# A change to a kernel

A Trainium2 kernel in raw Bass. Each change is traced through the code before it is run; then its result is given, and at the end why.

## The inputs

From the reference program:

~~~python
D_MODEL = 1024
BATCH = 1
SEQ = 256
DEPTH = 2
GRID_W = 64
MIX_W = D_MODEL
EPS = 1e-6
D_RNN = MIX_W
RNN_BLOCKS = 4
RNN_BW = D_RNN // RNN_BLOCKS
CONV_A_W = 4
CONV_A_LEFT = 2
LRU_C = 8.0
N_HEADS = 8
N_KV = 2
HEAD_DIM = MIX_W // N_HEADS
GROUP = N_HEADS // N_KV
ROPE_THETA = 10000.0
Q_BLOCK = 128
D_CONV = MIX_W
CONV_C_W = 3
CONV_C_LEFT = 1
N_BRANCH = 3
IN_SIZES = (D_RNN, D_RNN,
            N_HEADS * HEAD_DIM, N_KV * HEAD_DIM, N_KV * HEAD_DIM, N_HEADS * HEAD_DIM,
            D_CONV, D_CONV, D_CONV, D_CONV,
            N_BRANCH * D_MODEL)
N_IN = sum(IN_SIZES)
kernel_name = "hybrid_rglru_gqa_shortconv_encoder"
_drawn_inputs = setup_inputs
def setup_inputs(seed: int = 0) -> dict:
    key = jax.random.key(seed)
    ks = jax.random.split(key, 20)
    f32 = jnp.float32
    nrm = lambda k, shp, s: jax.random.normal(k, shp, f32) * s
    a8 = jax.random.uniform(ks[12], (DEPTH, 2, D_RNN), f32, minval=0.9, maxval=0.999)
    a = a8 ** (1.0 / LRU_C)
    lam = jnp.log(a) - jnp.log1p(-a)
    return {
        "x": nrm(ks[0], (BATCH, SEQ, D_MODEL), 1.0),
        "c": nrm(ks[1], (BATCH, D_MODEL), 1.0),
        "w_ada": nrm(ks[2], (DEPTH, D_MODEL, 3 * D_MODEL), 0.5 * D_MODEL ** -0.5),
        "b_ada": nrm(ks[3], (DEPTH, 3 * D_MODEL), 0.01),
        "norm_g": 1.0 + nrm(ks[4], (DEPTH, D_MODEL), 0.02),
        "w_in": nrm(ks[5], (DEPTH, D_MODEL, N_IN), D_MODEL ** -0.5),
        "conv_a_w": nrm(ks[6], (DEPTH, CONV_A_W, D_RNN), CONV_A_W ** -0.5),
        "conv_a_b": nrm(ks[7], (DEPTH, D_RNN), 0.01),
        "w_rg": nrm(ks[8], (DEPTH, 2, RNN_BLOCKS, RNN_BW, RNN_BW), RNN_BW ** -0.5),
        "b_rg": nrm(ks[9], (DEPTH, 2, D_RNN), 0.01),
        "w_ig": nrm(ks[10], (DEPTH, 2, RNN_BLOCKS, RNN_BW, RNN_BW), RNN_BW ** -0.5),
        "b_ig": nrm(ks[11], (DEPTH, 2, D_RNN), 0.01),
        "lru_lam": lam,
        "q_norm_g": 1.0 + nrm(ks[13], (DEPTH, HEAD_DIM), 0.02),
        "k_norm_g": 1.0 + nrm(ks[14], (DEPTH, HEAD_DIM), 0.02),
        "conv_c_w": nrm(ks[15], (DEPTH, CONV_C_W, D_CONV), CONV_C_W ** -0.5),
        "w_branch": nrm(ks[16], (DEPTH, N_BRANCH, MIX_W, D_MODEL), MIX_W ** -0.5),
        "w_out": nrm(ks[17], (DEPTH, D_MODEL, D_MODEL), D_MODEL ** -0.5),
    }
def setup_inputs(seed=0):
    import zlib
    import numpy as np
    out = dict(_drawn_inputs(seed))
    spreads = {}
    factors = {'conv_a_b': 3.445, 'b_rg': 51.629, 'b_ig': 8.0, 'q_norm_g': 8.0, 'k_norm_g': 8.0}
    for name, (base, spread) in spreads.items():
        noise = np.random.default_rng([zlib.crc32(name.encode()), seed]).standard_normal(out[name].shape)
        drawn = base * np.exp(spread * noise) if base else spread * noise
        out[name] = __import__('jax').numpy.asarray(drawn.astype(out[name].dtype))
    for name, factor in factors.items():
        out[name] = (out[name] * factor).astype(out[name].dtype)
    return out
~~~

## The kernel

This version passes the check below. Parts that the changes do not touch are left out, as marked.

~~~python
from contextlib import ExitStack
import numpy as np
import concourse.bass as bass
from concourse import mybir
F32 = mybir.dt.float32
F32R = mybir.dt.float32r
ALU = mybir.AluOpType
ACT = mybir.ActivationFunctionType
AX_X = mybir.AxisListType.X
D = 1024
SEQ = 256
DEPTH = 2
P = 128
CT = D // P
PAIRS = CT // 2
ST = SEQ // P
N_HEADS, N_KV, HD = 8, 2, 128
# ... lines 18 to 21 left out
EPS = 1e-6
# ... lines 23 to 25 left out
SCALE = float(HD) ** -0.5
SIZES = dict(xa=D, ga=D, q=D, k=N_KV * HD, v=N_KV * HD, gb=D, xc=D, bc=D, cc=D, gc=D, mg=N_BRANCH * D)
COLUMN = {}
# ... lines 29 to 37 left out
         + [("mg", 2 * BR_B), ("mg", 2 * BR_B + 1), ("br", 2 * BR_B), ("br", 2 * BR_B + 1), ("out", 0), ("out", 1)])
NU = len(UNITS)
# ... lines 40 to 48 stand in the diff
    for u in range(NU):
        plan.append(("unit", u))
        if u in ADA_AFTER and not (last and ADA_AFTER[u] < 4):
# ... lines 52 to 55 left out
def raw_plan(plan):
    count, slot_of, ready = [0] * RAW_SLOTS, {}, {}
    for pos, what in enumerate(plan):
        slot_of[what] = pos % RAW_SLOTS
        count[pos % RAW_SLOTS] += 16 * load_dmas(what)
        ready[what] = count[pos % RAW_SLOTS]
    return slot_of, ready, count
PLAN = {last: load_plan(last) for last in (False, True)}
# ... lines 64 to 70 stand in the diff
_b = 0
for _u, (_name, _) in enumerate(UNITS):
# ... lines 73 to 76 left out
PARAMS = dict(norm_g=8, b_ada=24, conv_a_w=32, conv_a_b=8, b_rg=16, b_ig=16, lru_lam=16, conv_c_w=24,
              q_norm_g=1, k_norm_g=1, c=8)
COL = {}
for _name in PARAMS:
    COL[_name] = sum(PARAMS[m] for m in list(PARAMS)[:list(PARAMS).index(_name)])
N_ROWS = sum(PARAMS.values())
COL["pos8"] = N_ROWS
# ... lines 84 to 95 stand in the diff
def trunk_program(nc, w_ada, w_in, w_rg, w_ig, w_branch, w_out, x, params, consts, out):
    w_in_v = w_in.rearrange("l (t p) n -> l p t n", p=P)
    w_ada_v = w_ada.rearrange("l (t p) n -> l p t n", p=P)
# ... lines 99 to 102 left out
    with ExitStack() as ctx:
        def sb(name, shape, dt=F32):
            return ctx.enter_context(nc.sbuf_tensor(name, shape, dt))
# ... lines 106 to 108 left out
        def sem(name, per_layer=0, ahead=False, starts=0):
            s = ctx.enter_context(nc.semaphore(name))
            gain[id(s)] = (per_layer, per_layer if ahead else starts)
            return s
        def at(s, l, n):
            per_layer, start = gain[id(s)]
            return l * per_layer + (start + n)
        raw = sb("raw", [P, RAW_SLOTS, 8 * 512])
        w_hi = sb("w_hi", [P, 4, 8 * P], F32R)
        w_lo = sb("w_lo", [P, 4, 8 * P], F32R)
        xT = sb("xT", [P, CT, SEQ])
# ... lines 120 to 125 left out
        qkv = sb("qkv", [P, 12, SEQ])
        buf_i = sb("buf_i", [P, CT, SEQ])
        buf_r = sb("buf_r", [P, CT, SEQ])
        buf_t = sb("buf_t", [P, CT, SEQ])
        ya = sb("ya", [P, CT, SEQ])
        xc = sb("xc", [P, 4, SEQ])
        tmp = sb("tmp", [P, 4, SEQ])
        probs = sb("probs", [P, 4, SEQ])
# ... lines 134 to 143 stand in the diff
        def yc(ch, n=1):
            if ch < 4:
                return padded[:, 4 + ch:4 + ch + n, CONV_A_LEFT:CONV_A_LEFT + SEQ]
            return ua[:, ch:ch + n, :]
        def whole(buffer):
            return lambda ch, n: buffer[:, ch:ch + n, :]
        yb = buf_t
# ... lines 151 to 159 stand in the diff
        scores = psum("scores", [P, 4, SEQ])
        turned = psum("turned", [P, 2, 512])
        sums = [scores[:, 0:2, :].rearrange("p a b -> p (a b)"), scores[:, 2:4, :].rearrange("p a b -> p (a b)")]
        mod_ps = scores[:, 2, :]
        raw_loaded = [sem(f"raw_loaded{i}", RAW_COUNT[i], starts=16) for i in range(RAW_SLOTS)]
        whi_ready = sem("whi_ready", NT)
# ... lines 166 to 180 stand in the diff
        ua_ready = sem("ua_ready", PAIRS)
        yhi_ready = sem("yhi_ready", 5 * PAIRS)
        y_ready = sem("y_ready", 5 * PAIRS)
# ... lines 184 to 186 left out
        q_normed = sem("q_normed", 5)
        q_rotated = sem("q_rotated", 5)
        q_ready = sem("q_ready", 5)
# ... lines 190 to 197 left out
        merged_ready = sem("merged_ready", PAIRS)
        scored = sem("scored", 4)
        max_ready = sem("max_ready", 4)
        exp_done = sem("exp_done", 4)
        probs_ready = sem("probs_ready", 4)
        probs_turned = sem("probs_turned", 4)
# ... lines 204 to 216 stand in the diff
        class Steps:
            def __init__(self, step, l):
                self.step, self.l, self.n = step, l, 0
            def next(self):
                self.n += 1
                return 1
            def now(self, back=0):
                return at(self.step, self.l, self.n - back)
        def raw_tile(n, slot_of):
            u, t = divmod(n, 4)
            slot = slot_of["unit", u]
            if UNITS[u][0] == "rg":
                return raw[:, slot, 1024 * t:1024 * (t + 1)].rearrange("p (k m) -> p k m", k=8)
            return raw[:, slot, :].rearrange("p (k m) -> p k m", k=8)[:, :, P * t:P * (t + 1)]
        def pair_ps(u, i):
            return stream[:, BANK[u, i][0], :].rearrange("p (a b) -> p a b", a=2)
        def bank(u, i):
            return BANK[u, i][0]
        def freed_at(l, u, i, layers_back=0):
            b, use = BANK[u, i]
            return at(bank_free[b], l, use + 1 - layers_back * BANK_USES[b])
# ... lines 238 to 263 stand in the diff
                    else:
                        name, part = UNITS[i]
                        if name == "rg":
                            for gate, w in enumerate((w_rg_v, w_ig_v)):
                                sync.dma_start(raw[:, slot, 2048 * gate:2048 * (gate + 1)].rearrange(
                                    "p (k m) -> p k m", k=8), w[l, part]).then_inc(raw_loaded[slot], 16)
                            continue
                        if name == "br":
                            branch, half = divmod(part, 2)
                            src = w_br_v[l, branch, :, :, 512 * half:512 * half + 512]
                        elif name == "out":
                            src = w_out_v[l, :, :, 512 * part:512 * part + 512]
                        else:
                            col = COLUMN["k" if name == "kv" else name] + 512 * part
                            src = w_in_v[l, :, :, col:col + 512]
                    sync.dma_start(dst, src).then_inc(raw_loaded[slot], 16)
# ... lines 280 to 282 left out
            for pair in range(PAIRS):
                sync.wait_ge(bank_free[bank(U_OUT + pair // 2, pair % 2)],
                             freed_at(DEPTH - 1, U_OUT + pair // 2, pair % 2))
                sync.dma_start(out[:, 2 * pair:2 * pair + 2, :], xT[:, 2 * pair:2 * pair + 2, :]).then_inc(stored, 16)
# ... lines 287 to 313 stand in the diff
                def squares(i):
                    u, pair = U["q", 0] + i // 2, i % 2
# ... lines 316 to 318 left out
                    if i < 5:
                        act.activation(tmp[:, 2 * (i % 2):2 * (i % 2) + 2, :], ps, ACT.Square).then_inc(q_squared, 1)
                    act.activation(qkv[:, 2 * i:2 * i + 2, :], ps, ACT.Copy).then_inc(bank_free[bank(u, pair)], 1)
                def q_norm(pairs):
                    r = probs[:, :, :].rearrange("p (i a) b -> p i (a b)", i=2)
                    for i in pairs:
# ... lines 325 to 327 left out
                        act.activation(r[:, i % 2, :], sums[i % 2], ACT.Ln, bias=eps_col,
                                       scale=1.0 / HD).then_inc(s_step, own.next())
                    act.wait_ge(s_step, own.now())
                    for i in pairs:
                        act.activation(r[:, i % 2, :], r[:, i % 2, :], ACT.Exp, scale=-0.5).then_inc(q_rstd, 1)
                def rg_sigmoids(d, t):
                    u = U["rg", d]
                    kind, half = divmod(t, 2)
                    if d == 1 and t == 0:
                        act.wait_ge(scanned, at(scanned, l, 2))
                    dst, bias = (buf_r, "b_rg") if kind == 0 else (buf_i, "b_ig")
                    for j in range(4):
                        ch = 4 * half + j
                        col = COL[bias] + 8 * d + ch
# ... lines 342 to 379 left out
                def softmax_exp(g):
# ... lines 381 to 383 left out
                    for j in range(4):
                        ins = act.activation(probs[:, j, :], scores[:, j, :], ACT.Exp, bias=stat[:, 1, j:j + 1],
                                             scale=SCALE, accum_out=stat[:, 2, j:j + 1])
# ... lines 387 to 395 left out
                def consume(u, pair):
                    name, part = UNITS[u]
                    act.wait_ge(tile_done, at(tile_done, l, 4 * u + 2 * pair + 2))
                    ps = pair_ps(u, pair)
                    if name == "xa":
                        ch = 4 * part + 2 * pair
                        act.activation(padded[:, ch:ch + 2, CONV_A_LEFT:CONV_A_LEFT + SEQ], ps, ACT.Copy).then_inc(bank_free[bank(u, pair)], 1)
# ... lines 403 to 405 left out
                    elif name == "xc":
                        if part == 1:
                            act.wait_ge(gated, at(gated, l, pair + 1))
                        act.activation(xc[:, 2 * pair:2 * pair + 2, :], ps, ACT.Copy).then_inc(bank_free[bank(u, pair)], 1)
                    elif name == "gc":
                        act.wait_ge(bank_free[bank(U["cc", part], pair)], freed_at(l, U["cc", part], pair))
                        act.activation(xc[:, 2 * pair:2 * pair + 2, :], ps, ACT.Sigmoid).then_inc(sigmoids, 1)
                    elif name in ("ga", "gb"):
                        silu_sigmoid((4 if name == "ga" else 8) + 2 * part + pair, u, pair)
# ... lines 415 to 438 stand in the diff
                    elif t % 2:
                        consume(u - 1, t // 2)
# ... lines 441 to 464 left out
                        split_y(3, i, whole(yb), y_hi)
                    if n in MERGED_AT:
# ... lines 467 to 480 stand in the diff
            def first_sum(a):
                if a < 3:
# ... lines 483 to 491 stand in the diff
                    else:
# ... lines 493 to 508 stand in the diff
                vec.wait_ge(v_first, done[0])
            vec.wait_ge(lam_exp, 2)
            chain(vec.tensor_scalar(s_l, e_l, 2.0, None, ALU.add))
# ... lines 512 to 518 left out
            chain(vec.tensor_scalar(sp, lam, -1.0, 0.0, ALU.mult, ALU.max))
            chain(vec.scalar_tensor_tensor(out=sp, in0=q_l, scalar=2.0, in1=sp, op0=ALU.mult, op1=ALU.add))
            for name, factor in (("pos8", LRU_C), ("neg8", -LRU_C), ("neg16", -2 * LRU_C)):
# ... lines 522 to 561 stand in the diff
                    vec.tensor_tensor(lo[:, s, :], src(2 * pair, 2), hi[:, s, :].bitcast(F32),
                                      ALU.subtract).then_inc(y_ready, 1)
                def conv(pair, src, shift0, taps, weight, bias, dst, src_tile, signal=None):
                    chs = (2 * pair, 2 * pair + 1)
                    for k in range(taps):
                        for i, ch in enumerate(chs):
                            win = src[:, src_tile + i, shift0 + k:shift0 + k + SEQ]
                            col = COL[weight] + 8 * k + ch
# ... lines 570 to 574 left out
                            else:
                                vec.wait_ge(v_step, own.now(back=1))
# ... lines 577 to 656 left out
                def consume(u, pair):
# ... lines 658 to 679 left out
                    elif name == "br":
                        branch, half = divmod(part, 2)
                        ch = 4 * half + 2 * pair
                        vec.wait_ge(tile_done, at(tile_done, l, 4 * u + 2 * pair + 2))
                        vec.wait_ge(bank_free[bank(U["mg", part], pair)], freed_at(l, U["mg", part], pair))
                        m, g = merged[:, ch:ch + 2, :], gates[:, ch:ch + 2, :]
                        if branch == BR_C:
                            vec.tensor_tensor(m, g, ps, ALU.mult).then_inc(bank_free[bank(u, pair)], 1)
                        else:
                            z = tmp[:, 2 * pair:2 * pair + 2, :]
                            vec.tensor_tensor(z, g, ps, ALU.mult).then_inc(bank_free[bank(u, pair)], 1)
                            vec.wait_ge(bank_free[bank(u, pair)], freed_at(l, u, pair))
# ... lines 692 to 694 left out
                            else:
# ... lines 696 to 702 stand in the diff
                                                           scalar=mods[:, 3, ch:ch + 1], in1=xT[:, ch, :],
                                                           op0=ALU.mult, op1=ALU.add)
                            if i == 0:
# ... lines 706 to 728 stand in the diff
                        split_y(0, (n - 6) // 2, whole(ua), y_hi, y_lo)
# ... lines 730 to 732 left out
                    if n == 23:
# ... lines 734 to 742 stand in the diff
                    for d, start in ((0, 28), (1, 48)):
                        if start <= n < start + 15:
                            rg_math(d, n - start)
                    for part, start in ((0, 34), (1, 54)):
                        if n in (start, start + 2):
                            pair = (n - start) // 2
                            vec.wait_ge(bank_free[bank(U["cc", part], pair)], freed_at(l, U["cc", part], pair))
# ... lines 750 to 764 left out
                    if n in (106, 108, 110, 112):
# ... lines 766 to 784 stand in the diff
                    for k in range(8):
# ... lines 786 to 797 stand in the diff
        @block.tensor
        def _(pe):
# ... lines 800 to 825 stand in the diff
                    wl = w_lo[:, t, P * blk:P * (blk + 1)]
# ... lines 827 to 829 left out
                def bank_wait(u, i):
                    b, use = BANK[u, i]
                    pe.wait_ge(bank_free[b], at(bank_free[b], l, use))
                def product(n, hi, lo, ready=None, per=1, base=0):
                    u, t = divmod(n, 4)
                    pe.wait_ge(wlo_ready, at(wlo_ready, l, n + 1))
# ... lines 836 to 843 left out
                def rg_product(n):
                    u, t = divmod(n, 4)
                    half = t % 2
                    pe.wait_ge(wlo_ready, at(wlo_ready, l, n + 1))
# ... lines 848 to 855 left out
                    ins.then_inc(tile_done, 1)
                def q_sum(i):
# ... lines 858 to 860 left out
                    sq = tmp[:, 2 * (i % 2):2 * (i % 2) + 2, :].rearrange("p a b -> p (a b)")
# ... lines 862 to 867 stand in the diff
                              start=True, stop=True).then_inc(q_rotated, 1)
                def v_turn():
                    pe.wait_ge(bank_free[bank(U["kv", 0], 1)], freed_at(l, U["kv", 0], 1))
                    pe.wait_ge(q_ready, at(q_ready, l, 4))
                    for s in range(ST):
                        for j in range(N_KV):
# ... lines 874 to 883 stand in the diff
                        for s in range(ST):
                            ins = pe.matmul(scores[:, 2 * i + s, :], qkv[:, 2 * g + i, P * s:P * (s + 1)],
                                            qkv[:, 8 + g // 2, :], start=True, stop=True)
                    ins.then_inc(scored, 1)
# ... lines 888 to 899 left out
                def attention_out(g):
                    pe.wait_ge(probsT_ready, at(probsT_ready, l, 2 * g + 2))
                    for s in range(ST):
# ... lines 903 to 913 stand in the diff
                    if n in Q_SUM_AT:
# ... lines 915 to 921 stand in the diff
                    if n in (73, 81, 89, 97):
# ... lines 923 to 930 stand in the diff
                        rg_product(n)
                    elif name == "br":
                        first = t == 0 and part % 2 == 0
                        i = {BR_C: 1, BR_A: 2, BR_B: 3}[part // 2]
                        product(n, y_hi, y_lo, y_ready if first else None, 2, PAIRS * i)
                    elif name == "out":
# ... lines 937 to 942 stand in the diff
def shape_constants():
    k = np.zeros((P, N_CONST), np.float32)
    k[:, C_ID:C_ID + P] = np.eye(P, dtype=np.float32)
    for m in range(P):
        if m % 64 < 32:
# ... lines 948 to 954 stand in the diff
    for p in range(P):
        at = (tok // GRID_W if p < half else tok % GRID_W).astype(np.float32)
# ... lines 957 to 983 left out
~~~

## The check

Each version is built for the chip and then run in the instruction-level simulator with its race detector on. The run must end, and the outputs must be finite and agree with the reference within bounds. A version can fail by a data race, a semaphore race, a deadlock, NaN or inf, wrong values, a read of memory that it has not written, or a refusal by the build. The simulator fills memory that was never written with NaN and refuses most reads of bytes that still belong to an earlier tile.

## Change 1, to the kernel above

~~~diff
--- before.py
+++ after.py
@@ -40,9 +40,8 @@
 NT = 4 * NU
 U = {name: i for i, name in enumerate(UNITS)}
 U_OUT = U["out", 0]
-NADA = 6
-ADA_AFTER = {7: 0, 9: 1, 11: 2, 13: 3, 15: 4, 26: 5}
-ADA_SUM_AT = {4 * u + 4: a for u, a in ADA_AFTER.items()}
+ADA_AFTER = {7: 4, 9: 5, 22: 0, 24: 1, 26: 2, 28: 3}
+GATE_AT = 54
 RAW_SLOTS = 3
 def load_plan(last):
     plan = []
@@ -64,7 +63,6 @@
 RAW = {last: raw_plan(PLAN[last]) for last in (False, True)}
 RAW_COUNT = RAW[False][2]
 assert len(PLAN[False]) % RAW_SLOTS == 0
-ADA_ORDER = {last: [i for kind, i in PLAN[last] if kind == "ada"] for last in (False, True)}
 BANKS = 4
 BANK = {}
 BANK_USES = [0] * BANKS
@@ -84,12 +82,13 @@
 COL["neg8"] = N_ROWS + 16
 COL["neg16"] = N_ROWS + 32
 N_COLS = N_ROWS + 48
-C_ID, C_ROT, C_ONE, C_COS, C_SIN = 0, P, 2 * P, 3 * P, 3 * P + 2 * SEQ
-N_CONST = 3 * P + 4 * SEQ
+C_ID, C_ROT, C_COS, C_SIN = 0, P, 2 * P, 2 * P + 2 * SEQ
+N_CONST = 2 * P + 4 * SEQ
 MERGED_AT = (122, 124, 126, 127)
 Q_SUM_AT = (12, 14, 17, 19, 21)
-Q_ROTATE_AT = (18, 19, 22, 23, 24)
-ROPE_AT = (21, 22, 25, 26, 27)
+Q_ROTATE_AT = (19, 20, 24, 25, 26)
+ROPE_AT = (22, 23, 27, 28, 29)
+V_TURN_AT, V_COPY_AT = 32, 35
 FIRST_SPLITS = 2
 V_STEPS = 112
 S_STEPS = 77
@@ -134,10 +133,12 @@
         probsT = sb("probsT", [P, ST, 2 * SEQ])
         vtok = sb("vtok", [P, ST, N_KV, HD])
         cst = sb("cst", [P, N_CONST])
+        ones = sb("ones", [P, P])[:, :]
         par = sb("par", [P, DEPTH, N_COLS])
         cur = sb("cur", [P, N_COLS])
         rstd = sb("rstd", [P, SEQ])
         eps_t = sb("eps_t", [P, 1])
+        warm = sb("warm", [P, 1])
         eps_col = eps_t[:, 0:1]
         mods = sb("mods", [P, 4, CT])
         stat = sb("stat", [P, 4, 4])
@@ -151,9 +152,10 @@
         merged = buf_r
         gates = buf_i
         small = tmp[:, 0, 0:8 * 32].rearrange("p (a b) -> p a b", a=8)
+        next_sums = [qkv[:, 2 * a:2 * a + 2, :].rearrange("p a b -> p (a b)") for a in range(4)]
+        gate_sums = [probs[:, 2 * i:2 * i + 2, :].rearrange("p a b -> p (a b)") for i in range(2)]
         ident = cst[:, C_ID:C_ID + P]
         rot = cst[:, C_ROT:C_ROT + P]
-        ones = cst[:, C_ONE:C_ONE + P]
         cos2 = cst[:, C_COS:C_COS + 2 * SEQ]
         sin2 = cst[:, C_SIN:C_SIN + 2 * SEQ]
         stream = psum("stream", [P, BANKS, 512])
@@ -166,15 +168,17 @@
         wlo_ready = sem("wlo_ready", NT, ahead=True)
         tile_done = sem("tile_done", NT, ahead=True)
         bank_free = [sem(f"bank_free{b}", BANK_USES[b], ahead=True) for b in range(BANKS)]
-        ada_summed = sem("ada_summed", NADA)
-        ada_done = sem("ada_done", NADA)
-        mods_part = sem("mods_part", NADA)
+        next_summed = sem("next_summed", 4)
+        gate_summed = sem("gate_summed", 2)
+        next_done = sem("next_done", 1)
+        gate_done = sem("gate_done", 1)
+        gate_ready = sem("gate_ready", 1)
         x_squared = sem("x_squared", PAIRS)
         x_summed = sem("x_summed", 1)
         x_rstd = sem("x_rstd", 1)
         cur_ready = sem("cur_ready", 1)
         x_root = sem("x_root", 1)
-        mods_ready = sem("mods_ready", 1, starts=1)
+        mods_ready = sem("mods_ready", 2)
         x_gained = sem("x_gained", CT)
         hhi_ready = sem("hhi_ready", CT)
         h_ready = sem("h_ready", CT)
@@ -204,13 +208,14 @@
         probsT_ready = sem("probsT_ready", 8)
         o_summed = sem("o_summed", 4)
         o_ready = sem("o_ready", 4)
-        p_step = sem("p_step", 9 * NADA)
+        p_step = sem("p_step", 10 * len(ADA_AFTER))
         v_step = sem("v_step", V_STEPS)
+        s_warm = sem("s_warm", 1)
         s_step = sem("s_step", S_STEPS)
-        loaded = sem("loaded")
-        first_ada = sem("first_ada")
-        first_summed = sem("first_summed")
-        first_done = sem("first_done")
+        params_loaded = sem("params_loaded")
+        x_loaded = sem("x_loaded")
+        consts_loaded = sem("consts_loaded")
+        first_ada = [sem(f"first_ada{i}") for i in range(2)]
         lam_exp = sem("lam_exp")
         v_first = sem("v_first")
         stored = sem("stored")
@@ -238,26 +243,30 @@
         block = ctx.enter_context(nc.Block())
         @block.sync
         def _(sync):
+            sync.dma_start(par[:, :, 0:N_ROWS], params).then_inc(params_loaded, 16)
             for i in range(3):
                 sync.dma_start(raw[:, i, :].rearrange("p (k m) -> p k m", k=8),
                                w_ada_v[0, :, :, 512 * i:512 * i + 512]).then_inc(raw_loaded[i], 16)
+            sync.dma_start(xT[:], x).then_inc(x_loaded, 16)
             for i, buffer in enumerate((buf_t, ya)):
                 sync.dma_start(buffer[:, :, :].rearrange("p a b -> p (a b)").rearrange("p (k m) -> p k m", k=4),
-                               w_ada_v[0, :, 4 * i:4 * i + 4, 1536:2048]).then_inc(first_ada, 16)
+                               w_ada_v[0, :, 4 * i:4 * i + 4, 1536:2048]).then_inc(first_ada[i], 16)
             def layer(l, last):
                 slot_of = RAW[last][0]
                 for pos, (kind, i) in enumerate(PLAN[last]):
                     slot = slot_of[kind, i]
                     if pos < RAW_SLOTS:
-                        sync.wait_ge(first_done, pos + 1)
+                        sync.wait_ge(next_summed, pos + 1)
                         user, ui = PLAN[False][pos - RAW_SLOTS]
                         sync.wait_ge(wlo_ready, at(wlo_ready, l, 4 * ui + 4 - NT))
                     else:
                         user, ui = PLAN[last][pos - RAW_SLOTS]
                         if user == "unit":
                             sync.wait_ge(wlo_ready, at(wlo_ready, l, 4 * ui + 4))
+                        elif ui >= 4:
+                            sync.wait_ge(gate_summed, at(gate_summed, l, ui - 3))
                         else:
-                            sync.wait_ge(ada_done, at(ada_done, l, ADA_ORDER[last].index(ui) + 1))
+                            sync.wait_ge(next_summed, at(next_summed, l + 1, ui + 1))
                     dst = raw[:, slot, :].rearrange("p (k m) -> p k m", k=8)
                     if kind == "ada":
                         src = w_ada_v[l + 1 if i < 4 else l, :, :, 512 * i:512 * i + 512]
@@ -287,27 +296,39 @@
             sync.wait_ge(stored, 16 * PAIRS)
         @block.scalar
         def _(act):
-            act.dma_start(par[:, :, 0:N_ROWS], params).then_inc(loaded, 16)
-            act.dma_start(xT[:], x).then_inc(loaded, 16)
-            act.dma_start(cst[:], consts).then_inc(loaded, 16)
             lam = par[:, :, COL["lru_lam"]:COL["lru_lam"] + 16]
             e_l = small[:, 0, :].rearrange("p (a b) -> p a b", a=DEPTH)
-            act.wait_ge(loaded, 48)
+            act.wait_ge(params_loaded, 16)
             act.activation(e_l, lam, ACT.Abs).then_inc(lam_exp, 1)
             act.wait_ge(lam_exp, 1)
             act.activation(e_l, e_l, ACT.Exp, scale=-1.0).then_inc(lam_exp, 1)
             act.wait_ge(v_first, 2)
+            act.wait_ge(x_loaded, 16)
+            def split_hi(l, n, last=False):
+                slot_of, raw_ready = RAW[last][:2]
+                u, t = divmod(n, 4)
+                if t == 0:
+                    slot = slot_of["unit", u]
+                    act.wait_ge(raw_loaded[slot], at(raw_loaded[slot], l, raw_ready["unit", u]))
+                act.wait_ge(tile_done, at(tile_done, l, n - 3))
+                act.activation(w_hi[:, t, :].rearrange("p (k m) -> p k m", k=8), raw_tile(n, slot_of),
+                               ACT.Copy).then_inc(whi_ready, 1)
+            def root_mean_square(l):
+                act.activation(warm[:], eps_col, ACT.Sqrt).then_inc(s_warm, 1)
+                for pair in range(PAIRS):
+                    act.wait_ge(bank_free[bank(U_OUT + pair // 2, pair % 2)],
+                                freed_at(l, U_OUT + pair // 2, pair % 2, layers_back=1))
+                    act.activation(buf_i[:, 2 * pair:2 * pair + 2, :], xT[:, 2 * pair:2 * pair + 2, :],
+                                   ACT.Square).then_inc(x_squared, 1)
+                if FIRST_SPLITS:
+                    split_hi(l, 0)
+                act.wait_ge(x_summed, at(x_summed, l, 1))
+                act.activation(rstd[:], scores[:, 0, :], ACT.Sqrt, bias=eps_col, scale=1.0 / D).then_inc(x_root, 1)
+                for n in range(1, FIRST_SPLITS):
+                    split_hi(l, n)
+            root_mean_square(0)
             def layer(l, last):
-                slot_of, raw_ready = RAW[last][:2]
                 own = Steps(s_step, l)
-                def split_hi(n):
-                    u, t = divmod(n, 4)
-                    if t == 0:
-                        slot = slot_of["unit", u]
-                        act.wait_ge(raw_loaded[slot], at(raw_loaded[slot], l, raw_ready["unit", u]))
-                    act.wait_ge(tile_done, at(tile_done, l, n - 3))
-                    act.activation(w_hi[:, t, :].rearrange("p (k m) -> p k m", k=8), raw_tile(n, slot_of),
-                                   ACT.Copy).then_inc(whi_ready, 1)
                 def split_y(i, pair, src, dst):
                     act.activation(dst[:, 2 * pair:2 * pair + 2, :], src(2 * pair, 2),
                                    ACT.Copy).then_inc(yhi_ready, 1)
@@ -415,24 +436,16 @@
                     elif name == "mg":
                         ch = 4 * (part % 2) + 2 * pair
                         act.activation(gates[:, ch:ch + 2, :], ps, ACT.Sigmoid).then_inc(bank_free[bank(u, pair)], 1)
-                for pair in range(PAIRS):
-                    act.wait_ge(bank_free[bank(U_OUT + pair // 2, pair % 2)],
-                                freed_at(l, U_OUT + pair // 2, pair % 2, layers_back=1))
-                    act.activation(buf_i[:, 2 * pair:2 * pair + 2, :], xT[:, 2 * pair:2 * pair + 2, :],
-                                   ACT.Square).then_inc(x_squared, 1)
-                act.wait_ge(x_summed, at(x_summed, l, 1))
-                act.activation(rstd[:], scores[:, 0, :], ACT.Sqrt, bias=eps_col, scale=1.0 / D).then_inc(x_root, 1)
-                for n in range(FIRST_SPLITS):
-                    split_hi(n)
                 for k in range(CT):
                     act.wait_ge(x_gained, at(x_gained, l, k + 1))
                     act.activation(h_hi[:, k, :], buf_r[:, k, :], ACT.Identity,
                                    bias=mods[:, 0, k:k + 1]).then_inc(hhi_ready, 1)
                 for n in range(FIRST_SPLITS, 4):
-                    split_hi(n)
+                    split_hi(l, n, last)
                 for n in range(4, NT):
                     u, t = divmod(n, 4)
-                    split_hi(n)
+                    if n < NT - 1:
+                        split_hi(l, n, last)
                     if UNITS[u - 1][0] == "rg":
                         act.wait_ge(tile_done, at(tile_done, l, 4 * (u - 1) + t + 1))
                         rg_sigmoids(UNITS[u - 1][1], t)
@@ -467,14 +480,18 @@
                         i = MERGED_AT.index(n)
                         act.wait_ge(merged_ready, at(merged_ready, l, i + 1))
                         split_y(4, i, whole(merged), h_hi)
+                split_hi(l, NT - 1, last)
+                if not last:
+                    root_mean_square(l + 1)
                 assert own.n == S_STEPS, own.n
             with act.Fori(0, DEPTH - 1) as l:
                 layer(l, False)
             layer(DEPTH - 1, True)
         @block.vector
         def _(vec):
+            vec.memset(eps_col, EPS).then_inc(v_first, 1)
+            vec.memset(ones, 1.0).then_inc(v_first, 1)
             vec.memset(padded[:, :, :], 0.0).then_inc(v_first, 1)
-            vec.memset(eps_col, EPS).then_inc(v_first, 1)
             vec.sem_inc(wlo_ready, NT)
             for b in range(BANKS):
                 vec.sem_inc(bank_free[b], BANK_USES[b])
@@ -483,9 +500,10 @@
                     vec.wait_ge(raw_loaded[a], 16)
                     blocks = [raw[:, a, 512 * k:512 * k + 512] for k in range(8)]
                 else:
-                    vec.wait_ge(first_ada, 32)
                     blocks = [t[:, 2 * k:2 * k + 2, :].rearrange("p a b -> p (a b)") for t in (buf_t, ya) for k in range(4)]
                 for k in range(8):
+                    if a == 3 and k % 4 == 0:
+                        vec.wait_ge(first_ada[k // 4], 16)
                     ck = par[:, 0, COL["c"] + k:COL["c"] + k + 1]
                     if k < 2:
                         ins = vec.tensor_scalar(blocks[k], blocks[k], ck, None, ALU.mult)
@@ -493,16 +511,16 @@
                         vec.wait_ge(v_first, done[0] - 1)
                         ins = vec.scalar_tensor_tensor(out=blocks[k % 2], in0=blocks[k], scalar=ck, in1=blocks[k % 2],
                                                        op0=ALU.mult, op1=ALU.add)
-                    if k < 7:
-                        ins.then_inc(v_first, 1)
-                        done[0] += 1
-                ins.then_inc(first_summed, 1)
-            vec.wait_ge(loaded, 48)
+                    ins.then_inc(v_first, 1)
+                    done[0] += 1
+                vec.wait_ge(v_first, done[0])
+                vec.tensor_tensor(next_sums[a], blocks[0], blocks[1], ALU.add).then_inc(next_summed, 1)
+            vec.wait_ge(params_loaded, 16)
             lam = par[:, :, COL["lru_lam"]:COL["lru_lam"] + 16]
             def scratch(i):
                 return small[:, i, :].rearrange("p (a b) -> p a b", a=DEPTH)
             e_l, s_l, s2, q_l, sp = (scratch(i) for i in range(5))
-            done = [2]
+            done = [3]
             def chain(instruction):
                 instruction.then_inc(v_first, 1)
                 done[0] += 1
@@ -522,40 +540,30 @@
                 chain(vec.tensor_scalar(par[:, :, COL[name]:COL[name] + 16], sp, factor, None, ALU.mult))
             for a in range(4):
                 first_sum(a)
-            vec.wait_ge(first_done, 4)
-            chain(vec.tensor_tensor(mods[:, 0:2, :], mod_ps[:, 0:16].rearrange("p (a b) -> p a b", a=2),
-                                    par[:, 0, COL["b_ada"]:COL["b_ada"] + 16].rearrange("p (a b) -> p a b", a=2),
-                                    ALU.add))
-            vec.scalar_tensor_tensor(out=mods[:, 2, :], in0=mods[:, 1, :], scalar=1.0,
-                                     in1=par[:, 0, COL["norm_g"]:COL["norm_g"] + 8], op0=ALU.add,
-                                     op1=ALU.mult).then_inc(mods_ready, 1)
+            def split_lo(l, n, last=False):
+                t = n % 4
+                vec.wait_ge(whi_ready, at(whi_ready, l, n + 1))
+                vec.tensor_tensor(w_lo[:, t, :].rearrange("p (k m) -> p k m", k=8), raw_tile(n, RAW[last][0]),
+                                  w_hi[:, t, :].bitcast(F32).rearrange("p (k m) -> p k m", k=8),
+                                  ALU.subtract).then_inc(wlo_ready, 1)
+            def input_rstd(l):
+                for n in range(FIRST_SPLITS):
+                    split_lo(l, n)
+                vec.wait_ge(x_root, at(x_root, l, 1))
+                vec.reciprocal(rstd[:], rstd[:]).then_inc(x_rstd, 1)
+            input_rstd(0)
             def layer(l, last):
-                slot_of = RAW[last][0]
                 own = Steps(v_step, l)
-                def split_lo(n):
-                    t = n % 4
-                    vec.wait_ge(whi_ready, at(whi_ready, l, n + 1))
-                    vec.tensor_tensor(w_lo[:, t, :].rearrange("p (k m) -> p k m", k=8), raw_tile(n, slot_of),
-                                      w_hi[:, t, :].bitcast(F32).rearrange("p (k m) -> p k m", k=8),
-                                      ALU.subtract).then_inc(wlo_ready, 1)
                 def h_low(k):
                     vec.wait_ge(hhi_ready, at(hhi_ready, l, k + 1))
                     vec.scalar_tensor_tensor(out=h_lo[:, k, :], in0=buf_r[:, k, :], scalar=mods[:, 0, k:k + 1],
                                              in1=h_hi[:, k, :].bitcast(F32), op0=ALU.add,
                                              op1=ALU.subtract).then_inc(h_ready, 1)
-                def ada_part(a):
-                    order = ADA_ORDER[last].index(a) + 1
-                    vec.wait_ge(ada_done, at(ada_done, l, order))
-                    b = COL["b_ada"] + 4 * a
-                    src = cur[:, b:b + 4] if a >= 4 else par[:, bass.ds(l + 1, 1), b:b + 4].rearrange("p a b -> p (a b)")
-                    dst = mods[:, (0, 1, 3)[a // 2], 4 * (a % 2):4 * (a % 2) + 4]
-                    vec.tensor_tensor(dst, mod_ps[:, 4 * a:4 * a + 4], src, ALU.add).then_inc(mods_part, 1)
-                    if a == 3:
-                        vec.wait_ge(mods_part, at(mods_part, l, order))
-                        g = COL["norm_g"]
-                        vec.scalar_tensor_tensor(out=mods[:, 2, :], in0=mods[:, 1, :], scalar=1.0,
-                                                 in1=par[:, bass.ds(l + 1, 1), g:g + 8].rearrange("p a b -> p (a b)"),
-                                                 op0=ALU.add, op1=ALU.mult).then_inc(mods_ready, 1)
+                def gate():
+                    vec.wait_ge(gate_done, at(gate_done, l, 1))
+                    b = COL["b_ada"] + 16
+                    vec.tensor_tensor(mods[:, 3, :], mod_ps[:, 16:24], cur[:, b:b + 8],
+                                      ALU.add).then_inc(gate_ready, 1)
                 def split_y(i, pair, src, hi, lo):
                     vec.wait_ge(yhi_ready, at(yhi_ready, l, PAIRS * i + pair + 1))
                     s = slice(2 * pair, 2 * pair + 2)
@@ -696,7 +704,7 @@
                                 ins.then_inc(v_step, own.next())
                     elif name == "out":
                         vec.wait_ge(tile_done, at(tile_done, l, 4 * u + 2 * pair + 2))
-                        vec.wait_ge(mods_part, at(mods_part, l, len(ADA_ORDER[last])))
+                        vec.wait_ge(gate_ready, at(gate_ready, l, 1))
                         for i in range(2):
                             ch = 4 * part + 2 * pair + i
                             ins = vec.scalar_tensor_tensor(out=xT[:, ch, :], in0=ps[:, i, :],
@@ -706,23 +714,29 @@
                                 ins.then_inc(v_step, own.next())
                         ins.then_inc(bank_free[bank(u, pair)], 1)
                 vec.tensor_copy(cur[:], par[:, bass.ds(l, 1), :].rearrange("p a b -> p (a b)")).then_inc(cur_ready, 1)
-                vec.wait_ge(x_root, at(x_root, l, 1))
-                vec.reciprocal(rstd[:], rstd[:]).then_inc(x_rstd, 1)
+                vec.wait_ge(cur_ready, at(cur_ready, l, 1))
+                vec.wait_ge(next_done, at(next_done, l, 1))
+                vec.tensor_tensor(mods[:, 0:2, :], mod_ps[:, 0:16].rearrange("p (a b) -> p a b", a=2),
+                                  cur[:, COL["b_ada"]:COL["b_ada"] + 16].rearrange("p (a b) -> p a b", a=2),
+                                  ALU.add).then_inc(mods_ready, 1)
+                vec.wait_ge(mods_ready, at(mods_ready, l, 1))
+                vec.scalar_tensor_tensor(out=mods[:, 2, :], in0=mods[:, 1, :], scalar=1.0,
+                                         in1=cur[:, COL["norm_g"]:COL["norm_g"] + 8], op0=ALU.add,
+                                         op1=ALU.mult).then_inc(mods_ready, 1)
                 vec.wait_ge(x_rstd, at(x_rstd, l, 1))
-                vec.wait_ge(mods_ready, at(mods_ready, l, 0))
+                vec.wait_ge(mods_ready, at(mods_ready, l, 2))
                 for k in range(CT):
                     vec.scalar_tensor_tensor(out=buf_r[:, k, :], in0=xT[:, k, :], scalar=mods[:, 2, k:k + 1],
                                              in1=rstd[:], op0=ALU.mult, op1=ALU.mult).then_inc(x_gained, 1)
                     if k >= 1:
                         h_low(k - 1)
-                    if k == 4:
-                        split_lo(0)
                 h_low(CT - 1)
-                for n in range(1, 4):
-                    split_lo(n)
+                for n in range(FIRST_SPLITS, 4):
+                    split_lo(l, n, last)
                 for n in range(4, NT):
                     u, t = divmod(n, 4)
-                    split_lo(n)
+                    if n < NT - 1:
+                        split_lo(l, n, last)
                     if UNITS[u - 1][0] != "rg" and t % 2:
                         consume(u - 1, t // 2)
                     if n in (6, 8, 10, 12):
@@ -734,9 +748,9 @@
                         q_norm(4)
                     if n in ROPE_AT:
                         rope(ROPE_AT.index(n))
-                    if n - 3 in ADA_SUM_AT and ADA_SUM_AT[n - 3] in ADA_ORDER[last]:
-                        ada_part(ADA_SUM_AT[n - 3])
-                    if n == 30:
+                    if n == GATE_AT + 4:
+                        gate()
+                    if n == V_COPY_AT:
                         vec.wait_ge(v_turned, at(v_turned, l, 1))
                         vec.tensor_copy(vtok[:, :, :, :].rearrange("p a b c -> p (a b c)"),
                                         turned[:, 1, :]).then_inc(v_ready, 1)
@@ -766,19 +780,24 @@
                         split_y(3, (n - 106) // 2, whole(yb), y_hi, y_lo)
                     if n in MERGED_AT:
                         split_y(4, MERGED_AT.index(n), whole(merged), h_hi, h_lo)
+                split_lo(l, NT - 1, last)
                 for pair in range(2):
                     consume(NU - 1, pair)
+                if not last:
+                    input_rstd(l + 1)
                 assert own.n == V_STEPS, own.n
             with vec.Fori(0, DEPTH - 1) as l:
                 layer(l, False)
             layer(DEPTH - 1, True)
         @block.gpsimd
         def _(pool):
-            pool.wait_ge(loaded, 48)
+            pool.wait_ge(params_loaded, 16)
+            pool.wait_ge(raw_loaded[0], 32)
+            pool.dma_start(cst[:], consts).then_inc(consts_loaded, 16)
             def layer(l, last):
                 slot_of, raw_ready = RAW[last][:2]
                 own = Steps(p_step, l)
-                for a in ADA_ORDER[last]:
+                for a in [i for kind, i in PLAN[last] if kind == "ada"]:
                     slot = slot_of["ada", a]
                     w = raw[:, slot, :]
                     pool.wait_ge(raw_loaded[slot], at(raw_loaded[slot], l, raw_ready["ada", a]))
@@ -786,12 +805,19 @@
                         col = COL["c"] + k
                         pool.tensor_scalar(w[:, 512 * k:512 * k + 512], w[:, 512 * k:512 * k + 512],
                                            par[:, 0, col:col + 1], 1.0, ALU.mult, ALU.mult).then_inc(p_step, own.next())
+                    for half in (2048, 1024):
+                        pool.wait_ge(p_step, own.now())
+                        pool.tensor_tensor(w[:, 0:half], w[:, 0:half], w[:, half:2 * half],
+                                           ALU.add).then_inc(p_step, own.next())
                     pool.wait_ge(p_step, own.now())
-                    pool.tensor_tensor(w[:, 0:2048], w[:, 0:2048], w[:, 2048:4096],
-                                       ALU.add).then_inc(p_step, own.next())
-                    pool.wait_ge(p_step, own.now())
-                    pool.tensor_tensor(w[:, 0:1024], w[:, 0:1024], w[:, 1024:2048],
-                                       ALU.add).then_inc(ada_summed, 1)
+                    if a >= 4:
+                        pool.wait_ge(q_ready, at(q_ready, l, 5))
+                        pool.tensor_tensor(gate_sums[a - 4], w[:, 0:512], w[:, 512:1024],
+                                           ALU.add).then_inc(gate_summed, 1)
+                    else:
+                        pool.wait_ge(scored, at(scored, l, 4))
+                        pool.tensor_tensor(next_sums[a], w[:, 0:512], w[:, 512:1024],
+                                           ALU.add).then_inc(next_summed, 1)
             with pool.Fori(0, DEPTH - 1) as l:
                 layer(l, False)
             layer(DEPTH - 1, True)
@@ -800,26 +826,18 @@
             pe.sem_inc(tile_done, NT)
             def column_sums(w, col):
                 for t in range(4):
-                    for half in range(2):
-                        o = 512 * half + P * t
-                        ins = pe.matmul(mod_ps[:, col + t:col + t + 1], w(o), ones[:, 0:1], start=half == 0,
-                                        stop=half == 1)
+                    ins = pe.matmul(mod_ps[:, col + t:col + t + 1], w[:, P * t:P * (t + 1)], ones[:, 0:1],
+                                    start=True, stop=True)
                 return ins
-            pe.wait_ge(loaded, 48)
-            for a in range(3):
-                pe.wait_ge(first_summed, a + 1)
-                column_sums(lambda o: raw[:, a, o:o + P], 4 * a).then_inc(first_done, 1)
-            pe.wait_ge(first_summed, 4)
-            column_sums(lambda o: buf_t[:, :, :].rearrange("p a b -> p (a b)")[:, o:o + P], 12).then_inc(first_done, 1)
+            def square_sums(l):
+                for k in range(CT):
+                    if k % 2 == 0:
+                        pe.wait_ge(x_squared, at(x_squared, l, k // 2 + 1))
+                    ins = pe.matmul(scores[:, 0, :], ones, buf_i[:, k, :], start=k == 0, stop=k == CT - 1)
+                ins.then_inc(x_summed, 1)
+            pe.wait_ge(v_first, 2)
+            square_sums(0)
             def layer(l, last):
-                slot_of = RAW[last][0]
-                def adaln(a):
-                    slot = slot_of["ada", a]
-                    order = ADA_ORDER[last].index(a)
-                    pe.wait_ge(ada_summed, at(ada_summed, l, order + 1))
-                    if order:
-                        pe.wait_ge(mods_part, at(mods_part, l, order))
-                    column_sums(lambda o: raw[:, slot, o:o + P], 4 * a).then_inc(ada_done, 1)
                 def three(ps, n, blk, hi, lo, first, last):
                     t = n % 4
                     wh = w_hi[:, t, P * blk:P * (blk + 1)]
@@ -862,6 +880,8 @@
                     pe.matmul(sums[i % 2], ones, sq, start=True, stop=True).then_inc(q_summed, 1)
                 def q_rotate(i):
                     pe.wait_ge(q_normed, at(q_normed, l, i + 1))
+                    if i == 0:
+                        pe.wait_ge(consts_loaded, 16)
                     if i >= 2:
                         pe.wait_ge(q_ready, at(q_ready, l, i - 1))
                     pe.matmul(turned[:, i % 2, :], rot, qkv[:, 2 * i:2 * i + 2, :].rearrange("p a b -> p (a b)"),
@@ -874,10 +894,15 @@
                             o = (N_KV * s + j) * HD
                             ins = pe.transpose(turned[:, 1, o:o + HD], qkv[:, 10 + j, P * s:P * (s + 1)], ident)
                     ins.then_inc(v_turned, 1)
+                def gate():
+                    for i in range(2):
+                        pe.wait_ge(gate_summed, at(gate_summed, l, i + 1))
+                        ins = column_sums(gate_sums[i], 16 + 4 * i)
+                    ins.then_inc(gate_done, 1)
                 def attention_scores(g):
                     if g == 0:
                         pe.wait_ge(q_ready, at(q_ready, l, 5))
-                        pe.wait_ge(mods_part, at(mods_part, l, len(ADA_ORDER[last]) - 1))
+                        pe.wait_ge(gate_ready, at(gate_ready, l, 1))
                     else:
                         pe.wait_ge(exp_done, at(exp_done, l, g))
                     for i in range(2):
@@ -903,11 +928,10 @@
                         ins = pe.matmul(turned[:, 0, :], vtok[:, s, g // 2, :], probsT[:, s, :], start=s == 0,
                                         stop=s == ST - 1)
                     ins.then_inc(o_summed, 1)
-                for k in range(CT):
-                    if k % 2 == 0:
-                        pe.wait_ge(x_squared, at(x_squared, l, k // 2 + 1))
-                    ins = pe.matmul(scores[:, 0, :], ones, buf_i[:, k, :], start=k == 0, stop=k == CT - 1)
-                ins.then_inc(x_summed, 1)
+                for a in range(4):
+                    pe.wait_ge(next_summed, at(next_summed, l, a + 1))
+                    ins = column_sums(next_sums[a], 4 * a)
+                ins.then_inc(next_done, 1)
                 for n in range(NT):
                     u, t = divmod(n, 4)
                     name, part = UNITS[u]
@@ -915,7 +939,7 @@
                         q_sum(Q_SUM_AT.index(n))
                     if n in Q_ROTATE_AT:
                         q_rotate(Q_ROTATE_AT.index(n))
-                    if n == 26:
+                    if n == V_TURN_AT:
                         v_turn()
                     if n in (68, 76, 84, 92):
                         attention_scores((n - 68) // 8)
@@ -923,8 +947,8 @@
                         attention_turn((n - 73) // 8)
                     if n in (76, 84, 92, 100):
                         attention_out((n - 76) // 8)
-                    if n in ADA_SUM_AT and ADA_SUM_AT[n] in ADA_ORDER[last]:
-                        adaln(ADA_SUM_AT[n])
+                    if n == GATE_AT:
+                        gate()
                     if name == "rg":
                         if n == 4 * U["rg", 0]:
                             pe.wait_ge(y_ready, at(y_ready, l, PAIRS))
@@ -937,6 +961,8 @@
                         product(n, h_hi, h_lo, y_ready if n == 4 * U_OUT else None, 2, PAIRS * 4)
                     else:
                         product(n, h_hi, h_lo, h_ready if n == 0 else None)
+                if not last:
+                    square_sums(l + 1)
             with pe.Fori(0, DEPTH - 1) as l:
                 layer(l, False)
             layer(DEPTH - 1, True)
@@ -948,7 +974,6 @@
             k[m + 32, C_ROT + m] = -1.0
         else:
             k[m - 32, C_ROT + m] = 1.0
-    k[:, C_ONE:C_ONE + P] = 1.0
     half = HD // 2
     inv = (np.float32(ROPE_THETA) ** (-np.arange(0, half, 2, dtype=np.float32) / np.float32(half))).astype(np.float32)
     tok = np.arange(SEQ)
~~~

### Trace

1. The hunks in order.
   - Constants: `ADA_AFTER` moves the gate loads (4, 5) early and the next layer's (0 to 3) late. `GATE_AT = 54`; rope, rotate and V-turn positions shift. The ones block leaves `cst`.
   - Allocations: new SBUF `ones`, `warm`. Views `next_sums` (on `qkv` 0..7) and `gate_sums` (on `probs`).
   - Semaphores: `next_summed`, `gate_summed`, `next_done`, `gate_done`, `gate_ready`, `s_warm`, split load semaphores; `p_step` 10 per ada; `mods_ready` 2 per layer.
   - sync: params and x loaded there, new slot-reuse waits.
   - Scalar: `root_mean_square(l+1)` at the end of layer l, with the first two splits.
   - Vector: first sums go to `next_sums`; `input_rstd`; mods formed at layer start; `gate()`.
   - GpSimd: loads `cst`; a third add into `next_sums` or `gate_sums`.
   - TensorE: `square_sums`, column sums at layer start, gate at n=54.

2. Plan and slots. The listed unit names give xa 2, ga 2, q 2, kv 1, gb 2, rg 2, xc/bc/cc/gc 8, mg 6, br 6, out 2 = 33, so NT = 132. With six ada loads the plan has 39 entries, divisible by 3. Positions: ada4 8, ada5 11 (slot 2); ada0 25, ada1 28, ada2 31, ada3 34 (slot 1). Does `split_hi(l + 1, 0)` with default `last=False` use a wrong slot for layer 1? The two plans agree up to position 24, so unit 0 is slot 0 with the same ready count. Closed.

3. Does the load queue hang? Position 11 waits `gate_summed` 1, which needs `q_ready` 5 from `rope(4)` at n=29 (unit 7); units up to 9 are at positions ≤ 10. Position 14 (unit 12) waits `gate_summed` 2, which needs only ada5. Position 28 waits `at(next_summed, l + 1, 1)` = 4(l+1)+1, needing `scored` 4, issued at PE n=92 (unit 23). Units 23 and 24 sit at 26 and 27, already issued. `scored` 4 needs `exp_done` 3, which belongs to earlier groups. Positions 31, 34 and 37 wait for sums 2, 3 and 4 in the pool's order 4,5,0,1,2,3. No cycle.

4. `next_summed` has two writers. Vector gives 1..4 at startup; the pool gives 5..8 in layer 0. Could the pool's first come early? It follows `pool.wait_ge(scored, at(scored, l, 4))`, and the scores depend on h, which depends on `next_done`, after PE waited for 4. Ordered. In layer 1 `sync.wait_ge(next_summed, pos + 1)` is already met, and the `wlo_ready` wait on units 30 to 32 guards the slot.

5. `next_sums` on q heads. The last readers of `qkv` 0..7 as q heads are the score matmuls `qkv[:, 2*g+i, ...]`, with g up to 3. `scored` 4 is attached to the last matmul, and the Trainium skill's TensorE page says matmuls complete in program order. K and V lie at 8..11, untouched. The next overwrite is the scalar copy of q in the following layer, behind `tile_done` of products issued after `column_sums`. Closed.

6. `gate_sums` on `probs`. Earlier contents are `r` of `q_norm`; the vector's use precedes `q_normed`, then rotate, rope and `q_ready` 5, which the pool awaits. The later writer is `softmax_exp` after `scored`, and `attention_scores(0)` waits `gate_ready`, after `gate_done`. The body of `silu_sigmoid` and its destination are left out; no printed line puts it on `probs`.

7. PSUM banks. `scores` is 4 KiB: columns 0..1 in one bank, 2..3 (`mod_ps`, `sums[1]`) in the next. At layer start PE writes `mod_ps` while scalar may read `scores[:, 0, :]`: different banks. Vector reads `mod_ps` after `next_done`; the later write by `q_sum` follows products that waited `h_ready`. Gate columns 16..23 are written after `q_ready` 5, so the Ln reads of `sums` are over. `gate_ready` is attached to the read of `mod_ps[:, 16:24]`, and the scores wait for it. Each column sum is one start/stop matmul of N=1, so a cleared bit loses nothing. `square_sums(l+1)` rewrites bank 0 after all exps fed the later products. Closed.

8. Layer seam. Scalar ends with split 131, then Square waits on the out banks; vector does `split_lo` 131, consumes unit 32, then `input_rstd(l+1)`. PE finishes product 131, then `square_sums(l+1)`. Split 131 needs `tile_done` count 128, the product 127, which is earlier. `split_hi(l+1, 0)` waits (l+1)·132 + 132 − 3, the value after product 128 of layer l, the last user of slot t=0. Unit 0 of layer 1 loads after `wlo_ready` of unit 30. Scalar does the Sqrt before split 1; vector does `split_lo` 0, 1, then waits `x_root`. No cycle. `buf_i` holds gates, whose vector reads precede the out additions that free the banks.

9. Startup order. Is `v_first` ≥ 2 enough? Its first two increments now follow `eps_col` and `ones`, so scalar's bias read and PE's `square_sums(0)` are covered. `padded` is third; vector starts `done = [3]` and waits for it before the sums and mods that feed the xa tile. `params_loaded` precedes every coefficient read shown. `x_loaded` is awaited by scalar before Square; vector reads `xT` only after `x_root`. `first_ada[0]` and `[1]` guard k=0 and k=4 of a=3. In `first_sum` the wait `done[0] - 1` covers the same-parity accumulator two instructions back, and the final add waits for all. `warm` is never read.

10. mods. `cur` is copied, `cur_ready` awaited, then `mods[:, 0:2]` uses `b_ada` 0..15, `mods_ready` 1, then the gain with `norm_g`, `mods_ready` 2 awaited before use. The weights come from `l + 1` in layer l, so in layer l+1 `cur` is the matching bias. Gate bias column 16..23 matches ada 4 and 5. The gate is formed at n=58, before out at 124. Values agree.

11. Rotations. `q_rotate(4)` at PE n=26 waits `q_ready` 3 from `rope(2)` at vector n=27. `split_hi` 27 needs count 24, products up to 23; product 25 is already issued, so no cycle. `q_rotate(2)` at 24 needs `rope(0)` at 22. `v_turn` at 32 waits `q_ready` 4, so `turned[:, 1]` is free; the copy is at 35.

12. `cst` is loaded by the pool after `raw_loaded[0]` ≥ 32, met by unit 0's load. PE waits `consts_loaded` before `rot`; `ident` uses follow on PE. Rope's cos and sin reads are ordered if they follow `q_rotated`; the body of `rope` is left out. `rope(3)` and `rope(4)` at 28 and 29 now share trips with `rg_math(0, ...)`, whose scratch is also left out. Neither is shown to be at fault.

13. Pool arithmetic: 8 products plus halves 2048 and 1024 give 10 `p_step`, 60 per layer, matching. The pool touches SBUF only, each add waits for the prior step, and its partitions do not cross. Space: `cst` loses 512 bytes, `ones` takes 512, `warm` adds 4. Counting the printed buffers with six 8 KiB-class ones for the left-out lines gives about 212124 bytes before, against about 212,800; 4 bytes fit, even if rounded to 32.

14. Forecast: no printed access fails. The riskiest new access is the pool's write of `next_sums` over live q heads, closed by `pool.wait_ge(scored, at(scored, l, 4))`. Remaining doubt lies in the unseen scratch use of `rope`, `rg_math` and `silu_sigmoid`. A pass is expected.

Verdict before the run: it passes the check (chance of passing: 76 in 100).

### Result

The version passed the check.

## Why change 1 passed

A near version failed with a data race:

~~~text
RaceCondition: Single-core race (core 0)
READ(cst) without proper synchronization with prior op WRITE(cst) that updates consts_loaded to 16, but this READ only waited on consts_loaded >= 0. The prior op is SDMA packets on SWDGE queue 0 (qPoolDynamic) engines 0,1,2,3,4,5,6,7,8,9,10,11,12,13,14,15 (#0 on engine 0).
Prior Instruction I-3110 :  PL DMACopy wait:S[raw_loaded0]>=32 out=[dt.float32@cst_set:[[1280, 128], [1, 1280]]] in=[dt.float32@in_consts_set:[[1280, 128], [1, 1280]]] queue=qPoolDynamic mode=Copy oob_is_err=True cce_op=AluOpType.bypass single_packet=False ant_dge_precooked=False  update:S[consts_loaded]+=16
[cut]
~~~

From that version to this one:

~~~diff
--- before.py
+++ after.py
@@ -881,4 +881,6 @@
                 def q_rotate(i):
                     pe.wait_ge(q_normed, at(q_normed, l, i + 1))
+                    if i == 0:
+                        pe.wait_ge(consts_loaded, 16)
                     if i >= 2:
                         pe.wait_ge(q_ready, at(q_ready, l, i - 1))
~~~

Before the change PE ran `pe.wait_ge(loaded, 48)` ahead of its first matmul, which covered `cst`. The change removes that wait and moves the load to the pool queue: `pool.dma_start(cst[:], consts).then_inc(consts_loaded, 16)`, issued only after `pool.wait_ge(raw_loaded[0], 32)`.

`rot` and `ident` are still slices of `cst`. The new startup matmuls take the `ones` buffer that vector fills, guarded by `pe.wait_ge(v_first, 2)`, so the first printed PE use of `cst` is `rot` in `q_rotate(0)`. There `if i == 0:` with `pe.wait_ge(consts_loaded, 16)` holds PE until the full DMA count. The V transposes with `ident` follow on PE. The bodies of `rope` are left out; its cosine and sine reads are safe if they follow `q_rotated`.

The near version lacks only those two lines. Its message says a READ of `cst` "only waited on consts_loaded >= 0", with the pool DMACopy I-3110 as the prior write. The reader is cut off; likely it is the `rot` matmul.

The rule comes from the skill's DMA page: only the full increment of 16 shows that all data has landed, so here, where `cst` is the pool's only DMA, its reader needs a path to that count. The long gap in time before the rotation is not such a path; a chip run of the near version was not run.

The trace in hindsight. The forecast was right. Step 12 decided it: it followed `consts_loaded` from the pool's load to PE's wait before `rot`, and the near run shows that this wait carries the order. Step 14 ranked the pool's write of `next_sums` as riskiest, and its closing line holds too.

Step 13's "about 212124 bytes before" can be rebuilt to within 32 bytes: the printed buffers total 162876, five left-out ones of 8192 bytes add 40960, and `padded`, if it holds 8 rows of 260 columns, adds 8320. Those sizes stand in left-out lines; on that guess the fit under about 212,800 stands.

Steps 6, 11, 12 and 13 leaned on left-out lines: `silu_sigmoid`, `q_norm` on vector, `rg_math`, `rope` and the unseen allocations. The pass settles those doubts for the simulator only.

To carry over. When one load semaphore is split and a load moves to another queue, list every engine that reads that buffer and find, for its first read, a wait on the new semaphore's full count or an ordered path from one.
